# A change to a kernel

A Trainium2 kernel in raw Bass. Each change is traced through the code before it is run; then its result is given, and at the end why.

## The inputs

From the reference program:

~~~python
D_MODEL = 2048
BATCH = 1
SEQ = 256
DEPTH = 2
CHUNK = 64
Q_BLOCK = 128
HA = 8
A_NOPE = 128
A_ROPE = 64
A_V = 128
Q_RANK = 384
KV_RANK = 128
ROPE_THETA = 10000.0
HB = 4
B_DH = 64
HC = 4
C_DH = 128
LEFT_CHUNKS = 8
REL_CLIP = 256
REL_SIZE = REL_CLIP + CHUNK
MIX_WIDTH = HA * A_V + HB * 2 * B_DH + HC * C_DH
IN_SIZES = (Q_RANK, KV_RANK, A_ROPE,
            HB * 2 * B_DH, HB * 2 * B_DH, HB * 2 * B_DH,
            HC * C_DH, HC * C_DH, HC * C_DH)
IN_WIDTH = sum(IN_SIZES)
D_FF = 4 * D_MODEL
EPS = 1e-6
NEG = -1e30
DEPTH_2 = 1
N_META = 16
HEAD_DIM = 64
ATTN_WIDTH = D_MODEL // 2
N_HEADS = ATTN_WIDTH // HEAD_DIM
N_KV_HEADS = N_HEADS // 4
KV_GROUP = N_HEADS // N_KV_HEADS
KV_WIDTH = N_KV_HEADS * HEAD_DIM
SSM_WIDTH = D_MODEL - ATTN_WIDTH
SSM_GROUP_CH = 16
SSM_GROUPS = SSM_WIDTH // SSM_GROUP_CH
SSM_STATE = 64
WINDOW = 128
BLOCK = 128
PAD = BLOCK - N_META
D_FF_2 = 4 * D_MODEL
IN_WIDTH_2 = ATTN_WIDTH + 2 * KV_WIDTH + SSM_WIDTH
NORM_EPS = 1e-6
def setup_inputs(seed=0):
    out = dict(first_inputs(seed))
    for name, value in second_inputs(seed + 1).items():
        if name != "x":
            out[name + "_2"] = value
    return out
def setup_inputs(seed=0):
    import zlib
    import numpy as np
    out = dict(_drawn_inputs(seed))
    spreads = {}
    factors = {'attn_norm': 3.108,
     'q_a_norm': 8.0,
     'kv_a_norm': 8.0,
     'lambda_q2': 5.735,
     'diff_subln': 4.989,
     'rel_bias': 6.687,
     'ssm_lambda_re_2': 200.0,
     'ssm_lambda_im_2': 38.464,
     'ssm_log_step_2': 41.728,
     'ssm_b_re_2': 52.624,
     'ssm_b_im_2': 53.128,
     'ssm_c_re_2': 54.672,
     'ssm_c_im_2': 53.616}
    for name, (base, spread) in spreads.items():
        noise = np.random.default_rng([zlib.crc32(name.encode()), seed]).standard_normal(out[name].shape)
        drawn = base * np.exp(spread * noise) if base else spread * noise
        out[name] = __import__('jax').numpy.asarray(drawn.astype(out[name].dtype))
    for name, factor in factors.items():
        out[name] = (out[name] * factor).astype(out[name].dtype)
    return out
~~~

## The kernel

This version passes the check below. Parts that the changes do not touch are left out, as marked.

~~~python
from contextlib import ExitStack
import numpy as np
import concourse.bass as bass
from concourse import mybir
F32 = mybir.dt.float32
F32R = mybir.dt.float32r
ALU = mybir.AluOpType
ACT = mybir.ActivationFunctionType
AX_X = mybir.AxisListType.X
RADD = bass.bass_isa.ReduceOp.add
P = 128
D = 2048
# ... lines 13 to 34 left out
T2 = W2 // P
PAIRS = 32
STRIDE = 4
NQ = L2 // STRIDE
# ... lines 39 to 90 left out
def build(nc, stream, params, tables, tables2, cbias, xrow, gfin, metaT, smat, out, stabs, urow, yrow):
# ... lines 92 to 217 left out
    us = [place(f"us{i}", [P, STRIDE, NQ], where=region) for i in range(2)]
# ... lines 219 to 259 left out
    with ExitStack() as ctx:
        bank = [ctx.enter_context(nc.psum_tensor(f"bank{i}", [P, 512], F32)) for i in range(8)]
        def sem(name):
            return ctx.enter_context(nc.semaphore(name))
# ... lines 264 to 311 left out
        rt_ready = sem("rt_ready")
        qr_ready = sem("qr_ready")
        qb_ready = sem("qb_ready")
        score_done = sem("score_done")
        sb_ready = sem("sb_ready")
        nmax_ready = sem("nmax_ready")
        exp_done = sem("exp_done")
        rsum_ready = sem("rsum_ready")
        map_ready = sem("map_ready")
        pn_ready = sem("pn_ready")
        tr_done = sem("tr_done")
        pt_ready = sem("pt_ready")
        pv_done = sem("pv_done")
        ob_ready = sem("ob_ready")
        osq_ready = sem("osq_ready")
        oss_done = sem("oss_done")
        ostd_ready = sem("ostd_ready")
        orstd_ready = sem("orstd_ready")
        on_ready = sem("on_ready")
        onhi_ready = sem("onhi_ready")
        onlo_ready = sem("onlo_ready")
        ohi_ready = sem("ohi_ready")
        olo_ready = sem("olo_ready")
        ssm_chain = sem("ssm_chain")
        ssm_exp = sem("ssm_exp")
        ssm_const = sem("ssm_const")
        ssm_div = sem("ssm_div")
        ssm_trig = sem("ssm_trig")
        smat_landed = sem("smat_landed")
        build_chain = sem("build_chain")
        phase4_ready = sem("phase4_ready")
        abs4_ready = sem("abs4_ready")
        mats_ready = sem("mats_ready")
        mats_built = sem("mats_built")
        feed_added = sem("feed_added")
        tabs_out = sem("tabs_out")
        tabs_stored = sem("tabs_stored")
        drv_landed = [sem(f"drv_landed{i}") for i in range(2)]
        rdo_landed = [sem(f"rdo_landed{i}") for i in range(2)]
        trig_landed = [sem(f"trig_landed{i}") for i in range(3)]
        us_stored = sem("us_stored")
        u_landed = [sem(f"u_landed{i}") for i in range(2)]
        ys_ready = sem("ys_ready")
        ys_stored = sem("ys_stored")
        y_landed = sem("y_landed")
        meta_landed = sem("meta_landed")
        mg_ready = sem("mg_ready")
        xn_ready = sem("xn_ready")
        meta_hi = sem("meta_hi")
        bu_done = sem("bu_done")
        bu_out = sem("bu_out")
        drive_ready = sem("drive_ready")
        scan_ready = sem("scan_ready")
        turn_ready = sem("turn_ready")
        state_ready = sem("state_ready")
        y_done = sem("y_done")
        ksq_ready = sem("ksq_ready")
        kss_done = sem("kss_done")
        kstd_ready = sem("kstd_ready")
        krstd_ready = sem("krstd_ready")
        kn_ready = sem("kn_ready")
        ks_done = sem("ks_done")
        ks_ready = sem("ks_ready")
        v2t_done = sem("v2t_done")
        v2t_out = sem("v2t_out")
        qsq_ready = sem("qsq_ready")
        qss_done = sem("qss_done")
        qstd_ready = sem("qstd_ready")
        rq2_ready = sem("rq2_ready")
        bias2_ready = sem("bias2_ready")
        score2_done = sem("score2_done")
        sb2_ready = sem("sb2_ready")
        nmax2_ready = sem("nmax2_ready")
        exp2_done = sem("exp2_done")
        rsum2_ready = sem("rsum2_ready")
        pn2_ready = sem("pn2_ready")
        tr2_done = sem("tr2_done")
        pt2_ready = sem("pt2_ready")
        pv2_done = sem("pv2_done")
        gelu_sq = sem("gelu_sq")
        gelu_in = sem("gelu_in")
        gelu_tanh = sem("gelu_tanh")
        gelu_ready = sem("gelu_ready")
        ghi_ready = sem("ghi_ready")
        glo_ready = sem("glo_ready")
        gate_ready = sem("gate_ready")
        gated = sem("gated")
        ssq_ready = sem("ssq_ready")
        ssum_done = sem("ssum_done")
        asq_ready = sem("asq_ready")
        asum_done = sem("asum_done")
        hroot_ready = sem("hroot_ready")
        hrs_ready = sem("hrs_ready")
        shi_ready = sem("shi_ready")
        slo_ready = sem("slo_ready")
        ahi_ready = sem("ahi_ready")
        alo_ready = sem("alo_ready")
        stored = sem("stored")
        block = ctx.enter_context(nc.Block())
        TILES_LAYER = 2 * R_LAYER
        T_O = 2 * C_IN
        T_FFN = T_O + 2 * C_O
        T_UP = 2 * C_UP
        H_LAYER = FCH * T_UP
        F_LAYER = 2 * C_IN + H_LAYER
        T_FFN_LAST = 2 * T_UP * FCH - T_UP
        C2_LAYER = C_LAYER // 2
        OTHERS = GROUPS - HB
        T_B2 = DEPTH * TILES_LAYER
        T_GLU, T_O2 = T_B2 + 20, T_B2 + 24
        T_FFN2 = T_O2 + 16
        C2_B2 = DEPTH * C2_LAYER
# ... lines 424 to 430 stand in the diff
                      15: (12,), 16: (13,), 17: (14, 15)}
        SSM_SPLITS = {7: 0, 9: 1, 11: 2, 12: 3, 14: 4, 15: 5, 17: 6, 18: 7}
        SSM_ADDED = {9: 0, 12: 1, 15: 2, 18: 3}
        SSM_SUMS = 6
        FILLS = {11: (2,), 12: (3, 4), 13: (5, 6), 14: (7,), 15: (8, 9)}
        FILL_ORDER = (0, 1, 2, 10, 11, 12, 13, 6, 3, 4, 5, 7, 8, 9)
        RAW0_FREE, RAW1_FREE = 7, 14
        OUT_HALVES = {2: (0, 1), 3: (2, 3), 4: (4, 5), 5: (6, 7), 6: (8, 9), 7: (10, 11), 8: (12, 13), 9: (14,), 10: (15,)}
        OUT_SPLITS = {3: 2, 4: 3, 5: 4, 6: 5, 7: 6, 8: 7, 9: 8, 11: 9}
        OUT_ADDED = {4: 0, 6: 1, 8: 2, 11: 3}
        END = -1
        def gated_tiles(t):
            return [4 * (t // 2) + 2 * e + t % 2 for e in range(2)]
        def evacuated(T):
            return T + 6
        def pair_free(T, c):
            return evacuated(T - 3) if c == 0 else evacuated(T - 5)
        def bank_free(T, t):
            return evacuated(T - t - (5 if t < 2 else 1))
        def multiplied(T):
            return T + 3
        def lo_count(T, half):
            return 2 * T + half + 9
        def chunk_landed(c2):
            return 16 * c2 + 16
        @block.sync
        def _(sp):
            for c in range(NC):
                sp.dma_start(x[:, :, W * c:W * c + W], xrow[:, :, W * c:W * c + W]).then_inc(x_landed[c], 16)
            def load(c, i):
                sp.dma_start(raw[i][:], stream[c].rearrange("p (k n) -> p k n", k=KT)).then_inc(landed[i], 16)
            def load_behind(R, c, i):
                sp.wait_ge(lo_ready, 4 * R + 12)
                load(c, i)
            with sp.Fori(0, DEPTH) as l:
                sp.wait_ge(lo_ready, 4 * (l * R_LAYER - 2) + 12)
                for h, at_half in enumerate((half_landed, landed[0])):
                    sp.dma_start(raw[0][:, 8 * h:8 * h + 8, :], stream[l * C_LAYER][:, 2048 * h:2048 * h + 2048].rearrange("p (k n) -> p k n", n=CW))\
                        .then_inc(at_half, 16)
                load_behind(l * R_LAYER - 1, l * C_LAYER + 1, 1)
                sp.dma_start(cbias_sb[:], cbias[l]).then_inc(cb_landed, 16)
                with sp.Fori(0, (C_IN - 1) // 2) as q:
# ... lines 473 to 475 left out
                sp.wait_ge(uq_done, 14 * l + RAW0_FREE)
                load(l * C_LAYER + 18, 0)
                sp.wait_ge(uq_done, 14 * l + RAW0_FREE + 1)
                sp.dma_start(unread[:], stream[l * C_LAYER + 17][:, CE - 32:]).then_inc(landed[1], 16)
                sp.wait_ge(uq_done, 14 * l + RAW1_FREE)
# ... lines 481 to 487 left out
                def load_matrices(i):
                    sp.dma_start(sbc[:], smat[i]).then_inc(smat_landed, 16)
                def first_matrices():
                    sp.wait_ge(olo_ready, OTHERS * l + OTHERS)
                    sp.wait_ge(onlo_ready, HB * l + HB)
                    load_matrices(4 * l)
                def store_tables(i):
                    sp.wait_ge(tabs_out, i + 1)
                    sp.dma_start(stabs[i][:, 0:TAB_F], tabs[:]).then_inc(tabs_stored, 16)
                    sp.dma_start(stabs[i][:, TAB_F:TAB_ALL].rearrange("p (e j n) -> p e j n", e=2, j=PT),
                                 fmat[:, :, :, 1:POWERS, :].rearrange("p e j k n -> p e j (k n)")).then_inc(tabs_stored, 16)
                pair(0)
                pair(2)
                pair(4, first_matrices)
                with sp.Fori(0, 5) as q:
                    pair(6 + 2 * q)
                with sp.Fori(0, FCH - 1) as f:
                    def tables_and_matrices():
                        store_tables(4 * l + f)
                        load_matrices(4 * l + f + 1)
                    pair(16 + 16 * f, tables_and_matrices)
                    with sp.Fori(0, 7) as q:
                        pair(18 + 16 * f + 2 * q)
                pair(16 + 16 * (FCH - 1), lambda: store_tables(4 * l + FCH - 1))
                for q in range((C_LAYER - 20 - 66) // 2):
                    pair(66 + 2 * q)
            B2, R2 = DEPTH * C_LAYER, DEPTH * R_LAYER
            def chunk(c):
                load_behind(R2 + c - 2, B2 + c, c % 2)
            def load_drive(i):
                sp.dma_start(drv[i % 2][:].rearrange("p e j n -> p (e j n)"), stabs[i][:, TAB_E:TAB_TRIG]).then_inc(drv_landed[i % 2], 16)
            def load_trig(i):
                sp.dma_start(trig[i % 3][:].rearrange("p a n -> p (a n)"), stabs[i][:, TAB_TRIG:TAB_T]).then_inc(trig_landed[i % 3], 16)
            def load_readout(i):
                sp.dma_start(rdo[i % 2][:], stabs[i][:, TAB_T:TAB_ALL]).then_inc(rdo_landed[i % 2], 16)
            chunk(0)
            chunk(1)
            sp.wait_ge(tabs_stored, 32 * T2 + 1)
            sp.wait_ge(tile_done, multiplied(T_B2 - 1))
            load_drive(0)
            load_trig(0)
            load_drive(1)
            load_trig(1)
            chunk(2)
            load_readout(0)
            sp.wait_ge(u_landed[0], 16)
# ... lines 534 to 551 stand in the diff
            T_LAST = T_FFN2 + 2 * T_UP * FCH - T_UP
            for c in range(NC):
                for m in range(2):
                    sp.wait_ge(evac_done, evacuated(T_LAST + 4 * c + 2 * m + 1))
                    sp.dma_start(out[:, m, W * c:W * c + W], x[:, m, W * c:W * c + W]).then_inc(stored, 16)
            sp.wait_ge(stored, 32 * NC)
        @block.tensor
        def _(pe):
            pe.sem_inc(tile_done, 2)
            def mm(o, a, b, start, stop):
                return pe.matmul(o, a, b, start=start, stop=stop, skip_group_check=True)
            def row_with_meta(b, j, k):
                mm(bank[b][:, 0:L2], hi[j][:, k, :], xg[:, 0, k, :], k == 0, False)
                mm(bank[b][:, 0:L2], hi[j][:, k, :], xg[:, 1, k, :], False, False)
                return mm(bank[b][:, 0:L2], lo[j][:, k, :], xg[:, 0, k, :], False, k == KT - 1)
            def paired_row(b, j, k):
                o = bank[b][:, 0:2 * S].rearrange("p (e n) -> p e n", e=2)
                mm(o, hi[j][:, k, :], xg[:, :, k, META:], k == 0, False)
                return mm(bank[b][:, 0:S], lo[j][:, k, :], xg[:, 0, k, META:], False, k == KT - 1)
            def tile(T, b, j, before=None, free=None, row=paired_row, counts=1):
                pe.wait_ge(evac_done, evacuated(T - 4) if free is None else free)
                for h in range(2):
                    pe.wait_ge(lo_ready, lo_count(T, h))
                    for k in range(8 * h, 8 * h + 8):
                        if before is not None:
                            before(k)
                        last = row(b, j, k)
                last.then_inc(tile_done, counts)
            wide_hi, wide_lo = ([v[j][:].rearrange("p k n -> p (k n)").rearrange("p (k n) -> p k n", n=W) for j in range(2)]
                                for v in (hi, lo))
            def last_wide(T, c, k0):
                for m in range(2):
                    for i in range(4):
                        if m == 0 and i % 2 == 0:
                            pe.wait_ge(lo_ready, lo_count(T, i // 2))
                        k = (k0 + 12 + i) % KT
                        o = bank[2 * (c % 2) + m][:]
                        a_hi, a_lo = (v[:, k, P * m:P * m + P] for v in (act_hi, act_lo))
# ... lines 590 to 710 left out
            for l in range(DEPTH):
# ... lines 712 to 751 left out
                def sums(h):
                    pe.wait_ge(osq_ready, HB * l + h + 1)
                    mm(bank[2 + h % 2][:, 256:512], ones[:], osq[:, h, :], True, True).then_inc(oss_done, 1)
# ... lines 755 to 802 left out
                for j in range(12):
# ... lines 804 to 813 left out
                    if j in (7, 9, 11):
                        sums((j - 7) // 2)
                fill(1)
                for s in range(11, 17):
                    unit_step(s, 0, MLA0)
                    for i in FILLS.get(s, ()):
                        fill(i, (lambda: sums(3)) if s == 11 else None)
# ... lines 821 to 844 left out
                        if c and t == 0:
                            pe.wait_ge(evac_done, evacuated(T0 + T_O + 8 + 2 * c - 1))
                            turn_x(2 * l + 1, c - 1)
                ffn(T0 + T_FFN, l * H_LAYER, 2 * l + 1, 2 * l + 2, FCH * l)
            def drive(i):
                pe.wait_ge(u_landed[i % 2], 16 * (i // 2) + 16)
                pe.wait_ge(drv_landed[i % 2], 16 * (i // 2) + 16)
                if i >= 2:
                    pe.wait_ge(bu_out, i - 1)
                for e in range(2):
                    for j in range(PT):
                        last = mm(bank[4 + 2 * (i % 2) + e][:, NQ * j:NQ * j + NQ], drv[i % 2][:, e, j, :], u[:, i, NQ * j:NQ * j + NQ],
                                  True, True)
                last.then_inc(bu_done, 1)
            def read_out(i):
                pe.wait_ge(rdo_landed[i % 2], 16 * (i // 2) + 16)
                pe.wait_ge(state_ready, i + 1)
                if i:
                    pe.wait_ge(ys_ready, i)
                else:
                    pe.wait_ge(evac_done, evacuated(T_B2))
                for j in range(PT):
                    mm(bank[2][:, NQ * j:NQ * j + NQ], near[i % 2][:, j, :], u[:, i, NQ * j:NQ * j + NQ], True, False)
                    for e, w in enumerate((wr, wi)):
                        last = mm(bank[2][:, NQ * j + 1:NQ * j + NQ], far[i % 2][:, e, j, :], w[i % 2][:, NQ * j:NQ * j + NQ - 1],
                                  False, e == 1)
                last.then_inc(y_done, 1)
            def query_sums(t):
                pe.wait_ge(qsq_ready, t + 1)
                for a in range(2):
                    last = mm(bank[7][:, 16 * a + 2 * t:16 * a + 2 * t + 2], sq8[:, t, 128 * a:128 * a + 128],
                              table("halves")[:, 0:128:64], True, True)
                last.then_inc(qss_done, 1)
            def spread_inside(k):
                if k == 8:
                    spread(2)
            for s in range(SLOTS):
# ... lines 882 to 891 stand in the diff
                    if a:
                        pe.wait_ge(kstd_ready, a)
                    mm(bank[3][:, 0:L2], table("halves"), ks[:, a, :], True, True).then_inc(kss_done, 1)
                if s in VT2:
                    a = VT2.index(s)
                    pe.wait_ge(kstd_ready, 2)
                    pe.wait_ge(evac_done, evacuated(T_B2 + V0 + a))
                    if a:
                        pe.wait_ge(v2t_out, a)
                    for i in range(2):
                        pe.transpose(bank[3][:, 128 * i:128 * i + 128], v2[:, a, 128 * i:128 * i + 128], ident)
                    pe.transpose(bank[3][0:META, 256:384], v2[:, a, 256:L2], ident).then_inc(v2t_done, 1)
                if s in KSW:
                    a = KSW.index(s)
                    pe.wait_ge(v2t_out, 2)
                    pe.wait_ge(kn_ready, a + 1)
                    if a:
                        pe.wait_ge(ks_ready, a)
                    mm(bank[3][0:64, 0:L2], ident[:, 64:128], k2_own[:, a, 1, :], True, True)
                    mm(bank[3][64:128, 0:L2], ident[:, 0:64], k2_own[:, a, 0, :], True, True).then_inc(ks_done, 1)
                if Q0 + 2 <= s:
                    if s == Q0 + 2:
                        pe.wait_ge(bu_out, T2)
                    query_sums(s - Q0 - 2)
            def scores2(h):
                pe.wait_ge(sb2_ready, h - 1) if h >= 2 else pe.wait_ge(bu_out, T2)
                g = h // 4
                k = k2_own[:, g // 2, g % 2, :] if g % 2 == h % 2 else (k2_high if h % 2 else k2_low)[:, g // 2, :]
                q = q2[:, h // 2, :]
                mm(bank[4 + h % 2][:, 0:144], q[:, 0:128], k[:, 0:144], True, True)
                mm(bank[4 + h % 2][:, 144:416], q[:, 128:256], k, True, True).then_inc(score2_done, 1)
            def turn2(h):
                pe.wait_ge(pn2_ready, h + 1)
                if h >= 2:
                    pe.wait_ge(pt2_ready, h - 1)
                w = prob2[h % 4]
                for to, c in ((32, 273), (160, 1), (288, 145)):
# ... lines 929 to 1012 left out
        def _(act):
# ... lines 1014 to 1239 left out
                exps(MLA0)
                for i in (10, 11, 12, 13):
                    fill_out(i)
                exps(MLA0 + 1)
                out_split(1)
                for m in range(2, UNITS - MLA0 + 4):
                    unit_step(MLA0 + m, MLA0, UNITS)
                    if m in OUT_SPLITS:
                        out_split(OUT_SPLITS[m])
                def before_mlp(c):
                    gained(2 * l + 1, c, "mlp_g", l * KT)
                    squared(2 * l + 1, c)
                for c in range(NC):
                    for t in range(2):
                        i = 8 + 2 * c + t + 2
                        (split_wide if i < 16 else split)(T0 + T_O + i, c0 + 9 + i // 4, i // 2 % 2, t)
                        if c and t == 0:
                            before_mlp(c - 1)
                before_mlp(NC - 1)
                root(2 * l + 1)
                act.activation(xg_hi[:, :, 0:META], mg[:], ACT.Copy).then_inc(meta_hi, 1)
                def before_attn(c):
                    gained(2 * l + 2, c, "attn_g", (l + 1) * KT)
                    squared(2 * l + 2, c)
                    squared_final(l, c)
                act.wait_ge(gain_ready, 1)
                ffn(T0 + T_FFN, c0 + 13, l * H_LAYER, before_attn, FCH * l)
            act.wait_ge(mss_ready, 1)
            act.activation(rstd[:, 0:META], rstd[:, 0:META], ACT.Sqrt, bias=eps, scale=1.0 / D).then_inc(mstd_ready, 1)
            act.wait_ge(ss_ready, 5)
            act.activation(std, sf, ACT.Sqrt).then_inc(std_ready, 1)
            act.activation(xstd, st, ACT.Sqrt, bias=eps, scale=1.0 / D).then_inc(xstd_ready, 1)
            def split_after(T):
                c = (T + 2 - T_B2) // 2
                if T + 2 < T_O2:
                    split(T + 2, C2_B2 + c // 2, c % 2, T % 2)
                else:
                    split_wide(T + 2, C2_B2 + c // 2, c % 2, T % 2)
            def feed(i):
                act.wait_ge(evac_done, evacuated(T_B2 + i))
                act.dma_start(urow[i].rearrange("s p q -> p s q"), us[i % 2][:]).then_inc(us_stored, 16)
            def feed_back(i):
                act.wait_ge(us_stored, 16 * i + 16)
                act.dma_start(u[:, i, :], urow[i].rearrange("s (c j) q -> (s c) (j q)", j=PT)).then_inc(u_landed[i % 2], 16)
            def y_out(i):
                act.wait_ge(y_done, i + 1)
                if i >= 2:
                    act.wait_ge(ys_stored, 16 * i - 16)
                act.activation(ys[i % 2][:], bank[2][:, 0:MT], ACT.Copy).then_inc(ys_ready, 1)
                act.wait_ge(ys_ready, i + 1)
                act.dma_start(yrow[i].rearrange("s (c j) q -> (s c) (j q)", j=PT), ys[i % 2][:]).then_inc(ys_stored, 16)
            def y_back(i):
                act.wait_ge(ys_stored, 16 * i + 16)
                act.dma_start(u[:, i, :].rearrange("p (s q) -> p s q", s=STRIDE), yrow[i].rearrange("s p q -> p s q")).then_inc(y_landed, 16)
            y = u[:].rearrange("p t (s q) -> p t s q", s=STRIDE)[:, :, :, META // STRIDE:]
            gb = gbuf[:].rearrange("p t (s q) -> p t s q", s=STRIDE)
            def gelu_square():
                act.wait_ge(y_landed, 16 * T2)
                for t in range(T2):
                    last = act.activation(gb[:, t], y[:, t], ACT.Square)
                last.then_inc(gelu_sq, 1)
            def gelu_tangent():
                act.wait_ge(gelu_in, 2)
                act.activation(gbuf[:], gbuf[:], ACT.Tanh, scale=float(np.sqrt(2.0 / np.pi))).then_inc(gelu_tanh, 1)
            def gelu_high():
                act.wait_ge(gelu_ready, 1)
                for t in range(T2):
                    last = act.activation(act_hi[:, 8 + t, :].rearrange("p (q s) -> p s q", s=STRIDE), y[:, t], ACT.Copy, scale=0.5)
                last.then_inc(ghi_ready, 1)
            def query_squares(t):
# ... lines 1310 to 1321 stand in the diff
                    act.activation(ks[:, a, :], bank[3][:, 0:L2], ACT.Sqrt, bias=eps, scale=1.0 / HD2).then_inc(kstd_ready, 1)
                if s - 1 in VT2:
                    a = VT2.index(s - 1)
                    act.wait_ge(v2t_done, a + 1)
                    act.wait_ge(ssm_const, 1)
                    act.activation(vt2[:, :, 128 * a:128 * a + 128], bank[3][:, 0:256].rearrange("p (i n) -> p i n", i=2), ACT.Copy)
                    act.activation(vm2[0:META, 128 * a:128 * a + 128], bank[3][0:META, 256:384], ACT.Copy).then_inc(v2t_out, 1)
                if s - 1 in KSW:
                    a = KSW.index(s - 1)
                    act.wait_ge(ks_done, a + 1)
                    act.wait_ge(ssm_const, 2)
                    act.activation(k2_low[0:64, a, :], bank[3][0:64, 0:L2], ACT.Copy)
                    act.activation(k2_high[64:128, a, :], bank[3][64:128, 0:L2], ACT.Copy).then_inc(ks_ready, 1)
                if s >= Q0:
                    low_to(T_B2 + s, s % 2, q2[:, s - Q0, :])
                split_after(T_B2 + s)
                if s < T2:
                    feed(s)
                if s + 1 in KSS:
                    a = KSS.index(s + 1)
                    act.wait_ge(evac_done, evacuated(T_B2 + K0 + a))
                    act.activation(ks[:, a, :], k2[:, a, :], ACT.Square).then_inc(ksq_ready, 1)
                if s > Q0:
                    query_squares(s - Q0 - 1)
                if s == GELU_SQ:
                    gelu_square()
                if s == GELU_TANH:
                    gelu_tangent()
                if s == GELU_HIGH:
                    gelu_high()
            query_squares(T2 - 1)
            act.wait_ge(qss_done, T2)
            act.activation(sq2[:], bank[7][:, 0:2 * H2].rearrange("p (a h) -> p a h", a=2), ACT.Sqrt, bias=eps, scale=1.0 / HD2)\
                .then_inc(qstd_ready, 1)
            def gate_out(t):
                act.wait_ge(tile_done, multiplied(T_GLU + t))
                for e in range(2):
# ... lines 1359 to 1426 left out
        def _(dve):
# ... lines 1428 to 1713 left out
                                gained(2 * l + 1, NC - 1, "mlp_g", l * KT)
                        if c and t == 0:
                            gained(2 * l + 1, c - 1, "mlp_g", l * KT)
                summed(2 * l + 1)
                rooted_square(l)
                dve.wait_ge(meta_hi, l + 1)
                dve.tensor_tensor(xg_lo[:, :, 0:META], mg[:], xg_hi[:, :, 0:META].bitcast(F32), ALU.subtract)
                ffn(T0 + T_FFN, l * F_LAYER + 2 * C_IN, l + 1, lambda c: gained(2 * l + 2, c, "attn_g", (l + 1) * KT),
                    FCH * l)
            dve.wait_ge(mstd_ready, 1)
            dve.reciprocal(rstd[:, 0:META], rstd[:, 0:META])
            dve.wait_ge(sq_ready, 5 * 2 * NC)
            dve.wait_ge(sqf_ready, 4 * NC)
            dve.tensor_reduce(st, ss[:], AX_X, ALU.add)
            dve.tensor_reduce(sf, ssf[:], AX_X, ALU.add).then_inc(mean_chain, 1)
            dve.wait_ge(mean_chain, 1)
            dve.tensor_scalar(xrs, st, EPS / D, EPS * EPS, ALU.mult, ALU.add).then_inc(mean_chain, 1)
            dve.wait_ge(mean_chain, 2)
            dve.scalar_tensor_tensor(out=sf, in0=sf, scalar=1.0 / D, in1=xrs, op0=ALU.mult, op1=ALU.add).then_inc(ss_ready, 1)
            rooted(4)
            def split_after(T, halves=(0, 1)):
                for h in halves:
                    if T + 2 < T_O2:
                        split_half(T + 2, (T + 2 - T_B2) // 2 % 2, T % 2, h)
                    else:
                        split_wide_half(T + 2, (T + 2 - T_B2) // 2 % 2, T % 2, h)
            spread(2, lambda: split_after(T_B2))
            def out_of_psum(T, b, dst):
                dve.wait_ge(tile_done, multiplied(T))
                dve.tensor_tensor(dst, bank[b][:, 0:L2], rstd[:], ALU.mult).then_inc(evac_done, 1)
            def query_tile(i):
                F = F_LAYER * DEPTH + i + 1
                fold(T_B2 + Q0 + i, (Q0 + i) % 2, F, q2[:, i, :])
                split_after(T_B2 + Q0 + i, (0,))
                dve.wait_ge(folded, F)
                dve.tensor_tensor(q2[:, i, :], q2[:, i, :], rstd[:, META:], ALU.mult).then_inc(evac_done, 1)
                split_after(T_B2 + Q0 + i, (1,))
            def input_tile(i):
                dve.wait_ge(tile_done, multiplied(T_B2 + i))
                if i >= 2:
                    dve.wait_ge(us_stored, 16 * i - 16)
                dve.tensor_tensor(us[i % 2][:], bank[i % 2][:, 0:L2].rearrange("p (q s) -> p s q", s=STRIDE),
                                  rstd[:].rearrange("p (q s) -> p s q", s=STRIDE), ALU.mult).then_inc(evac_done, 1)
            def final_normed(t):
                if t == 0:
                    dve.wait_ge(xstd_ready, 1)
                    dve.reciprocal(xrs, xstd).then_inc(mean_chain, 1)
                    dve.wait_ge(mean_chain, 3)
                one = (slice(0, P), t % 2, slice(W * (t // 2), W * (t // 2) + W))
                last = dve.scalar_tensor_tensor(out=x[one], in0=x[one], scalar=xrs[:, t % 2:t % 2 + 1], in1=gfb[:, one[2]],
                                                op0=ALU.mult, op1=ALU.mult)
                if t == 2 * NC - 1:
                    last.then_inc(xn_ready, 1)
            def products(i):
                dve.wait_ge(bu_done, i + 1)
                dve.wait_ge(trig_landed[i % 3], 16 * (i // 3) + 16)
                if i >= 1:
                    dve.wait_ge(scan_ready, i)
                re, im = (bank[4 + 2 * (i % 2) + e][:, 0:MT] for e in range(2))
                c, s = trig[i % 3][:, 0, :], trig[i % 3][:, 1, :]
                for n, (a, w) in enumerate(((re, c), (im, s), (im, c), (re, s))):
                    last = dve.tensor_tensor(mprod[n][:], a, w, ALU.mult)
                last.then_inc(bu_out, 1)
            def driving(i):
                dve.wait_ge(bu_out, i + 1)
                dve.tensor_tensor(mprod[0][:], mprod[0][:], mprod[1][:], ALU.add)
                dve.tensor_tensor(mprod[2][:], mprod[2][:], mprod[3][:], ALU.subtract).then_inc(drive_ready, 1)
            def sums(i):
                dve.wait_ge(drive_ready, i + 1)
                if i >= 2:
                    dve.wait_ge(state_ready, i - 1)
                decay = trig[i % 3][:, 2, :]
                dve.tensor_tensor_scan(zr[i % 2][:], decay, mprod[0][:], 0.0, ALU.mult, ALU.add)
                dve.tensor_tensor_scan(zi[i % 2][:], decay, mprod[2][:], 0.0, ALU.mult, ALU.add).then_inc(scan_ready, 1)
            y = u[:].rearrange("p t (s q) -> p t s q", s=STRIDE)[:, :, :, META // STRIDE:]
            gb = gbuf[:].rearrange("p t (s q) -> p t s q", s=STRIDE)
            def gelu_argument():
                dve.wait_ge(gelu_sq, 1)
                dve.tensor_scalar(gbuf[:], gbuf[:], 0.044715, 1.0, ALU.mult, ALU.add).then_inc(gelu_in, 1)
                dve.wait_ge(gelu_in, 1)
                dve.wait_ge(y_landed, 16 * T2)
                for t in range(T2):
                    last = dve.tensor_tensor(gb[:, t], gb[:, t], y[:, t], ALU.mult)
                last.then_inc(gelu_in, 1)
            def gelu_twice():
                dve.wait_ge(gelu_tanh, 1)
                for t in range(T2):
                    last = dve.scalar_tensor_tensor(out=y[:, t], in0=gb[:, t], scalar=1.0, in1=y[:, t], op0=ALU.add, op1=ALU.mult)
                last.then_inc(gelu_ready, 1)
            def gelu_low():
                dve.wait_ge(ghi_ready, 1)
                for t in range(T2):
                    a_hi, a_lo = (v[:, 8 + t, :].rearrange("p (q s) -> p s q", s=STRIDE) for v in (act_hi, act_lo))
                    last = dve.scalar_tensor_tensor(out=a_lo, in0=y[:, t], scalar=0.5, in1=a_hi.bitcast(F32), op0=ALU.mult, op1=ALU.subtract)
                last.then_inc(glo_ready, 1)
            for s in range(SLOTS):
                if s < K0:
                    input_tile(s)
                elif s < Q0:
                    out_of_psum(T_B2 + s, s % 2, k2[:, s - K0, :] if s < V0 else v2[:, s - V0, :])
                if 0 < s < Q0:
                    split_after(T_B2 + s)
                elif s >= Q0:
# ... lines 1817 to 1826 stand in the diff
                    dve.wait_ge(kstd_ready, a + 1)
                    dve.reciprocal(ks[:, a, :], ks[:, a, :]).then_inc(krstd_ready, 1)
                    dve.wait_ge(krstd_ready, a + 1)
                    for e in range(2):
                        r = slice(64 * e, 64 * e + 64)
                        last = dve.scalar_tensor_tensor(out=k2_own[r, a, e, :], in0=k2[r, a, :], scalar=qk_g[r], in1=ks[r, a, :],
                                                        op0=ALU.mult, op1=ALU.mult)
                    last.then_inc(kn_ready, 1)
                if s == GELU_SQ:
                    gelu_argument()
                if s == GELU_TANH:
                    gelu_twice()
                if s == GELU_HIGH:
                    gelu_low()
            dve.wait_ge(qstd_ready, 1)
            dve.reciprocal(rq2[:], sq2[:]).then_inc(rq2_ready, 1)
            def gate_times(t):
                for e in range(2):
                    n = 4 * (t // 2) + 2 * e + t % 2
                    dve.wait_ge(gate_ready, 2 * t + e + 1)
                    out, own = (v.rearrange("p (q s) -> p q s", s=STRIDE) for v in (gbuf[:, n, :], gate[e][:]))
                    dve.scalar_tensor_tensor(out=out, in0=own, scalar=1.0, in1=y[:, n].rearrange("p s q -> p q s"), op0=ALU.add,
                                             op1=ALU.mult).then_inc(gated, 1)
                dve.wait_ge(gated, 2 * t + 2)
                dve.sem_inc(evac_done, 1)
                split_after(T_GLU + t)
            def gated_low(t):
                for n in gated_tiles(t):
                    dve.wait_ge(shi_ready, 2 * t + n // 2 % 2 + 1)
                    dve.scalar_tensor_tensor(out=act_lo[:, n, :], in0=gbuf[:, n, :], scalar=par_at("ssm2_g", n),
                                             in1=act_hi[:, n, :].bitcast(F32), op0=ALU.mult, op1=ALU.subtract).then_inc(slo_ready, 1)
            def heads_low(j):
                dve.wait_ge(ahi_ready, j + 1)
                dve.wait_ge(asq_ready, j + 1)
                dve.scalar_tensor_tensor(out=act_lo[:, T2 + j, :], in0=bank[j % 2][:, 0:S], scalar=par_at("attn2_g", j),
                                         in1=act_hi[:, T2 + j, :].bitcast(F32), op0=ALU.mult, op1=ALU.subtract).then_inc(alo_ready, 1)
            def half_rooted(i):
# ... lines 1864 to 1929 left out
        def _(pool):
# ... lines 1931 to 2099 left out
            for l in range(DEPTH):
# ... lines 2101 to 2108 left out
                def products(t, a, b, cos, sin):
                    for i, (v, w) in enumerate(((a, cos), (b, sin), (b, cos), (a, sin))):
                        last = pool.tensor_tensor(t[i], v, w, ALU.mult)
                    return last
# ... lines 2113 to 2136 left out
                products([rt[:, i] for i in range(4)], rq[:, 0], rq[:, 1], cos2, sin2).then_inc(rt_ready, 1)
# ... lines 2138 to 2168 left out
            for i in range(T2):
                c, s = trig[i % 3][:, 0, :], trig[i % 3][:, 1, :]
                pool.wait_ge(scan_ready, i + 1)
                if i >= 2:
                    pool.wait_ge(y_done, i - 1)
                if i >= 1:
                    pool.wait_ge(state_ready, i)
# ... lines 2176 to 2180 left out
                pool.tensor_tensor(wi[i % 2][:], pprod[2][:], pprod[3][:], ALU.add).then_inc(state_ready, 1)
            pool.wait_ge(y_done, T2)
# ... lines 2183 to 2341 left out
def kernel(**inputs):
# ... lines 2343 to 2348 left out
    for n, shape in (("stabs", (T2, P, TAB_ALL)), ("urow", (T2, STRIDE, P, NQ)), ("yrow", (T2, STRIDE, P, NQ))):
# ... lines 2350 to 2353 left out
~~~

## The check

Each version is built for the chip and then run in the instruction-level simulator with its race detector on. The run must end, and the outputs must be finite and agree with the reference within bounds. A version can fail by a data race, a semaphore race, a deadlock, NaN or inf, wrong values, a read of memory that it has not written, or a refusal by the build. The simulator fills memory that was never written with NaN and refuses most reads of bytes that still belong to an earlier tile. The race detector takes semaphore waits and drains, with what follows from them, as order. Queue order serves between TensorE's matmuls and transposes, except in the row-tile case below; on another engine it does not order a compute instruction's write after an earlier compute instruction's read, whatever the distance. It also counts as data races, when nothing orders them, two engines on one PSUM bank and 32-partition quadrant, reads included; two matmuls from different row tiles of one tiling mode into one bank and quadrant; and two Pool instructions in which different Q7 cores both read or both write the same 16 partitions, the cores being counted from each operand's start partition. A wait on an engine's compute instruction covers its earlier compute instructions. Most reads of SBUF or PSUM bytes last written under another tensor's name are refused, padding included.

## Change 1, to the kernel above

~~~diff
--- before.py
+++ after.py
@@ -424,7 +424,7 @@
         H_B2 = DEPTH * H_LAYER
         U0, K0, V0, Q0, SLOTS = 0, 8, 10, 12, 20
         KSS, VT2, KSW = (11, 12), (14, 15), (17, 18)
-        GELU_SQ, GELU_TANH, GELU_HIGH = 14, 16, 17
+        GELU_SQ, GELU_TANH, GELU_HIGH = 15, 17, 18
         GATE_HALVES = {-2: (0, 1), -1: (2, 3), 0: (4,), 1: (5,), 2: (6,), 3: (7,)}
         GATED = {-1: 0, 0: 1, 2: 2, 4: 3}
         SSM_HALVES = {5: (0,), 6: (1,), 7: (2,), 8: (3,), 9: (4,), 10: (5,), 11: (6, 7), 12: (8,), 13: (9,), 14: (10, 11),
@@ -534,18 +534,19 @@
             load_trig(2)
             load_readout(1)
             sp.wait_ge(u_landed[1], 16)
-            for s in range(1, 12):
-                if 0 <= s - 2 and s < T2:
-                    sp.wait_ge(bu_done, s - 1)
-                    load_drive(s)
+            for s in range(1, 13):
+                i = s - 1
+                if 0 <= i - 2 and i < T2:
+                    sp.wait_ge(bu_done, i - 1)
+                    load_drive(i)
                 if s % 2 == 1 and s < 10:
                     chunk((s + 1) // 2 + 2)
-                if 0 <= s - 3 and s < T2:
-                    sp.wait_ge(state_ready, s - 2)
-                    load_trig(s)
-                if 0 <= s - 4 and s - 2 < T2:
-                    sp.wait_ge(y_done, s - 3)
-                    load_readout(s - 2)
+                if 0 <= i - 3 and i < T2:
+                    sp.wait_ge(state_ready, i - 2)
+                    load_trig(i)
+                if 0 <= i - 4 and i - 2 < T2:
+                    sp.wait_ge(y_done, i - 3)
+                    load_readout(i - 2)
             with sp.Fori(0, (C_ALL - B2 - 8) // 2) as q:
                 for i in range(2):
                     load_behind(R2 + 6 + 2 * q + i, B2 + 8 + 2 * q + i, i)
@@ -882,10 +883,10 @@
                 T = T_B2 + s
                 tile(T, s % 2, s % 2, residual_ready(4, evacuated(T_B2 - 1)) if s == 0 else spread_inside if s == 1 else None,
                      bank_free(T, s) if s < 2 else evacuated(T - 2), row_with_meta if s < Q0 else paired_row)
-                if 2 <= s < T2 + 2:
-                    drive(s - 2)
-                if 4 <= s < T2 + 4:
-                    read_out(s - 4)
+                if 3 <= s < T2 + 3:
+                    drive(s - 3)
+                if 5 <= s < T2 + 5:
+                    read_out(s - 5)
                 if s in KSS:
                     a = KSS.index(s)
                     pe.wait_ge(ksq_ready, a + 1)
@@ -1310,12 +1311,12 @@
                 act.wait_ge(evac_done, evacuated(T_B2 + Q0 + t))
                 act.activation(sq8[:, t, :], q2[:, t, :], ACT.Square).then_inc(qsq_ready, 1)
             for s in range(SLOTS):
+                if 7 <= s < T2 + 7:
+                    y_back(s - 7)
                 if 6 <= s < T2 + 6:
-                    y_back(s - 6)
-                if 5 <= s < T2 + 5:
-                    y_out(s - 5)
-                if 1 <= s < T2 + 1:
-                    feed_back(s - 1)
+                    y_out(s - 6)
+                if 2 <= s < T2 + 2:
+                    feed_back(s - 2)
                 if s - 1 in KSS:
                     a = KSS.index(s - 1)
                     act.wait_ge(kss_done, a + 1)
@@ -1817,10 +1818,10 @@
                     query_tile(s - Q0)
                 if s < 2 * NC:
                     final_normed(s)
-                if 2 <= s < T2 + 2:
-                    products(s - 2)
-                    driving(s - 2)
-                    sums(s - 2)
+                if 3 <= s < T2 + 3:
+                    products(s - 3)
+                    driving(s - 3)
+                    sums(s - 3)
                 if s - 2 in KSS:
                     a = KSS.index(s - 2)
                     dve.wait_ge(ssm_const, 1)
~~~

### Trace

1. Hunks in order.
 - (a) `GELU_SQ, GELU_TANH, GELU_HIGH` go from 14, 16, 17 to 15, 17, 18. This touches gbuf, u, act_hi, act_lo and gelu_sq, gelu_in, gelu_tanh, gelu_ready, ghi_ready.
 - (b) The SP loop becomes `range(1, 13)` with `i = s - 1` for the drive, trig and readout loads. `chunk` stays on s.
 - (c) On PE, `drive` moves to `s - 3` (banks 4-7) and `read_out` to `s - 5` (bank 2).
 - (d) On ACT, `y_back` moves to `s - 7`, `y_out` to `s - 6` and `feed_back` to `s - 2`. `feed(s)` stays at slot s. This touches us_stored, u_landed, ys_stored and y_landed.
 - (e) On DVE, `products`, `driving` and `sums` move to `s - 3`.

2. SP loads. s=1 issues chunk(3), and s=2 issues nothing. At s=3, i=2: bu_done>=1, then load_drive(2), then chunk(4). At s=4, i=3: bu_done>=2, drive 3, state_ready>=1, trig 3. At s=5, i=4: bu_done>=3, drive 4, chunk(5), state_ready>=2, trig 4, y_done>=1, readout 2. At s=8, i=7: drive 7, trig 7, readout 5. At s=10, i=9: y_done>=6, readout 7. s=11 and s=12 load nothing. All eight of each set are loaded. Buffer reuse: load_drive(i) follows drive(i-2), load_trig(i) follows state i-3, and the readout follows read_out two back. The guards are unchanged.

3. Can the chunks now cycle? Tile s+2 is split in slot s, so chunk(3) (tiles 6, 7) is needed in slot 4. SP first passes `sp.wait_ge(u_landed[1], 16)`, met by feed_back(1) at the start of ACT slot 3. That needs slot 2's split of tile 4 from chunk(2), which was issued before either u_landed wait. chunk(4) is needed in slot 6 and sits behind bu_done 1 (PE slot 3). chunk(5) is needed in slot 8 and sits behind bu_done 3 (slot 5). chunk(7) is needed in slot 12 and sits behind y_done 4 (slot 8). No cycle.

4. PE, DVE and Pool. drive(0) runs in PE slot 3 after feed_back(0) in ACT slot 2. products(0) runs in DVE slot 3, and its scan feeds Pool's state 1. read_out(0) in slot 5 waits for state_ready 1. For i=4, drive(4) in slot 7 waits bu_out>=3, which is products(2) in DVE slot 5. Last trip: drive(7) and products(7) in slot 10, read_out(7) in slot 12. read_out(i) in slot i+5 waits ys_ready i, given by y_out(i-1) at the start of ACT slot i+5. That needs only PE work already issued.

5. Banks. Do the later drives meet query_sums in bank 7? drive(7) ends in slot 10. query_sums starts in slot 14 after `pe.wait_ge(bu_out, T2)`, so DVE's reads are finished. scores2 in banks 4-5 carries the same wait. Bank 2 is used until slot 12 and y_out(7) in slot 13, while KSS, VT2 and KSW use bank 3. No conflict appears.

6. GELU. y_back(7) is issued in ACT slot 14 and gelu_square runs in slot 15 with `act.wait_ge(y_landed, 16 * T2)`. This is the total over all eight, so mixed increments do not matter. gelu_argument in DVE slot 15 waits gelu_sq, gelu_tangent in slot 17 waits gelu_in 2, and gelu_twice waits gelu_tanh. High and low run in slot 18, below SLOTS=20. Readers of act_hi beyond that are partly left out; the printed chain is ordered.

7. y path. Slot s runs y_back(s-7), waiting ys_stored>=16(s-6), then y_out(s-6), which stores number s-6. Store s-7 is therefore complete before store s-6 is issued, leaving one in flight as before. Both calls moved together.

8. us path. Here `feed_back` moved and `feed` did not. In the old slot s, feed_back(s-1) waited us_stored>=16s (stores 0..s-1 complete) and feed(s) was issued after it. At most one store incremented us_stored at any time.
 - New slot 1: feed(1) is issued with no us_stored wait before it on ACT, so feed(0) may still be in flight.
 - New slot 2: feed_back(0) waits us_stored>=16, while feed(0) and feed(1) are both pending on that one semaphore.
 - Middle, slot 5: feed_back(3) waits 64 while store 4, issued in slot 4, may be in flight beside store 3.
 - Last, slot 9: feed_back(7) waits 128. That is the total, so this trip is safe.

9. Does another line order feed(0)'s completion before feed(1)'s issue? feed(1) first waits `act.wait_ge(evac_done, evacuated(T_B2 + i))`, from input_tile(1). input_tile has `if i >= 2: dve.wait_ge(us_stored, 16 * i - 16)`, so i=1 waits for nothing. For i=4 it waits 48, which is stores 0..2, not store 3. The split waits concern tiles and chunks. In slot 4 ACT has passed only feed_back(2)'s wait of 48. No printed line covers store s-1.

10. Does the queue order serve? Both are ACT DMAs. The Trainium skill's DMA page states that completion is not FIFO per issuing engine, and that two DMAs in flight on one semaphore can fill the count early. Each of the 16 engines posts its own +1, so 16 can be reached with part from store 0 and part from store 1. feed_back(0) could then read urow[0] before it has all landed. input_tile(2)'s wait of 16 has the same ambiguity, and it would overwrite us[0] under store 0.

11. Is u_landed, split by parity, any worse? feed_back(i) still follows us_stored for feed(i), and feed_back(i-2) is now issued immediately before feed(i) in slot i. Its increments share a semaphore with feed_back(i) two trips later. The per-engine strongly ordered increments of feed(i) follow feed_back(i-2)'s earlier writes, assuming both use all 16 engines, so a full count for feed(i) would cover it. The full-count premise is itself weakened by step 8 for middle i. The primary fault remains us_stored.

12. Weighing. Loads, banks, the y path and GELU keep their order, and no cycle or missing load is found. The distance feed→feed_back grew from one slot to two on a single semaphore, leaving two stores in flight whose increments can both meet feed_back(0)'s wait of 16. The forecast is a semaphore race on us_stored, first met at that wait or at input_tile(2). The remaining doubt is whether the detector takes same-queue DMA completions as ordered, in which case the version would pass.

Verdict before the run: it fails with a semaphore race (chance of passing: 30 in 100).

### Result

The version failed with a semaphore race.

~~~text
SemaphoreRace: Activation (I-15804) waits for semaphore $196 us_stored >= 16, which can be met by Activation (I-15797) (incremented it to 16) and also by Activation (I-15802) (incremented it to 32): on hardware the wait may pass after either.
~~~

## Trying a fix

Steps 8 to 10 found this: `us_stored >= 16` is `feed_back(0)`'s wait; the increments to 16 and 32 are `feed(0)`'s and `feed(1)`'s. `feed(i)` must first wait for the earlier stores' count, which covers `input_tile` too and needs no second semaphore.

~~~diff
--- before.py
+++ after.py
@@ -1279,4 +1279,6 @@
             def feed(i):
                 act.wait_ge(evac_done, evacuated(T_B2 + i))
+                if i:
+                    act.wait_ge(us_stored, 16 * i)
                 act.dma_start(urow[i].rearrange("s p q -> p s q"), us[i % 2][:]).then_inc(us_stored, 16)
             def feed_back(i):
~~~

Store i is now issued only after all 16 * i earlier increments, so it comes after every increment counted by `feed_back(i - 1)` and `input_tile(i + 1)`. The new wait needs only stores already issued, hence no cycle, and all slot moves stay. The remaining risk is a second fault on `u_landed`, where `feed_back(i - 2)` and `feed_back(i)` share a semaphore; a full count of `feed(i)` still lies between them. Chance of passing: 85 in 100.

The patched version passed the check.

The run confirms the cause and the added wait; the patched version was not run on a chip. The patch cures the fault: every slot move stays. It gives up the overlap of two stores. "must first wait" is too strong: one semaphore per `us` buffer, with counts to match, would also separate the counts, at the price of one more semaphore. The wait could also stand in `input_tile(i)`, as a wait for `16 * i` from i = 1 on, because `feed(i)` waits for the `evac_done` count that this tile gives. The wait in `input_tile(i)` was not run.

## Why change 1 failed

The deciding rule is in the message and in the Trainium skill's DMA page: completion is not FIFO per issuing engine, and two DMAs in flight on one semaphore can fill a count early. Before the change, `feed_back(s - 1)` stood ahead of `feed(s)` in slot s, and its wait for 16s kept the stores apart. A chip could be harmed (not run): `feed_back(0)` could read `urow[0]`, or `input_tile(2)` overwrite `us[0]`, before store 0 has finished.

The trace in hindsight. The forecast was right, and by the real cause. Step 8 decided it by setting the unmoved `feed` against the moved `feed_back`; steps 9 and 10 closed the escapes. One phrase is false, in step 11: "issued immediately before feed(i) in slot i". `split_after(T_B2 + s)` always stands between them; the order it claims does hold. Step 11 also guessed "assuming both use all 16 engines". The patched version leaves the semaphores and waits of `u_landed` as they were, so the checker has no objection there; the chip side stays open. Step 12's doubt is settled: the detector does not take the increments of these two stores on one semaphore as ordered by their queue. Step 6 left some readers of `act_hi` unseen; the pass shows no checker fault there.

To carry over. When a software pipeline delays a DMA's consumer by a slot but not its producer, recount the DMAs in flight on each semaphore. The wait in the consumer may have been what kept the next DMA from sharing the count.
